# A change to a kernel

A Trainium2 kernel in raw Bass. Each change is traced through the code before it is run; then its result is given, and at the end why.

## The inputs

From the reference program:

~~~python
D_MODEL = 1024
BATCH = 1
SEQ = 512
DEPTH = 1
N_META = 16
M_HEADS = 4
M_HEAD_DIM = D_MODEL // 8
M_WIDTH = M_HEADS * M_HEAD_DIM
M_CHUNK = 64
CONV_WIDTH = 4
A_HEADS = 8
A_HEAD_DIM = D_MODEL // 16
A_WIDTH = A_HEADS * A_HEAD_DIM
KV_RANK = D_MODEL // 8
IDX_HEADS = 4
IDX_DIM = 64
IDX_SCALE = (IDX_HEADS * IDX_DIM) ** -0.5
TOPK_MAX = 256
Q_BLOCK = 128
REL_BUCKETS = 32
REL_MAX_EXACT = 16
REL_MAX_DIST = 128
N_EXPERTS = 16
N_GROUPS = 4
TOPK_EXPERTS = 2
D_EXPERT = D_MODEL // 2
DN_ALPHA = (2 * DEPTH) ** 0.25
DN_BETA = (8 * DEPTH) ** -0.25
IN_SPLITS = (M_WIDTH, M_WIDTH, M_WIDTH, M_WIDTH, M_HEADS, M_HEADS,
             A_WIDTH, KV_RANK, IDX_HEADS * IDX_DIM, IDX_DIM, IDX_HEADS,
             D_MODEL, D_MODEL)
N_IN = sum(IN_SPLITS)
kernel_name = 'hybrid_mlstm_dsa_moe_deepnorm'
_drawn_inputs = setup_inputs
def setup_inputs(seed: int = 0) -> dict:
    key = jax.random.key(seed)
    ks = jax.random.split(key, 26)
    nrm = lambda k, shape, s: jax.random.normal(k, shape, jnp.float32) * s
    gain = lambda k, shape: 1.0 + nrm(k, shape, 0.02)
    L, D, E = DEPTH, D_MODEL, N_EXPERTS
    b_if = jnp.concatenate([nrm(ks[5], (L, M_HEADS), 0.1),
                            jnp.linspace(3.0, 6.0, M_HEADS)[None] + nrm(ks[6], (L, M_HEADS), 0.1)], axis=-1)
    return {
        'x': nrm(ks[0], (BATCH, SEQ, D), 1.0),
        'meta_tokens': nrm(ks[1], (N_META, D), 1.0),
        'ln_in_g': gain(ks[2], (D,)),
        'ln_in_b': nrm(ks[3], (D,), 0.02),
        'w_in': nrm(ks[4], (L, D, N_IN), D ** -0.5),
        'conv_w': nrm(ks[7], (L, CONV_WIDTH, 2 * M_WIDTH), CONV_WIDTH ** -0.5),
        'b_if': b_if,
        'mnorm_g': gain(ks[8], (L, M_WIDTH)),
        'kv_norm_g': gain(ks[9], (L, KV_RANK)),
        'w_uk': nrm(ks[10], (L, A_HEADS, KV_RANK, A_HEAD_DIM), KV_RANK ** -0.5),
        'w_uv': nrm(ks[11], (L, A_HEADS, KV_RANK, A_HEAD_DIM), KV_RANK ** -0.5),
        'w_branch_m': nrm(ks[12], (L, M_WIDTH, D), M_WIDTH ** -0.5),
        'w_branch_a': nrm(ks[13], (L, A_WIDTH, D), A_WIDTH ** -0.5),
        'w_out': nrm(ks[14], (L, D, D), D ** -0.5 * DN_BETA),
        'ln1_g': gain(ks[15], (L, D)),
        'ln1_b': nrm(ks[16], (L, D), 0.02),
        'w_router': nrm(ks[17], (D, E), D ** -0.5),
        'b_router': nrm(ks[18], (E,), 0.01),
        'w_gate': nrm(ks[19], (L, E, D, D_EXPERT), D ** -0.5),
        'w_up': nrm(ks[20], (L, E, D, D_EXPERT), D ** -0.5),
        'w_down': nrm(ks[21], (L, E, D_EXPERT, D), D_EXPERT ** -0.5 * DN_BETA),
        'ln2_g': gain(ks[22], (L, D)),
        'ln2_b': nrm(ks[23], (L, D), 0.02),
        'rel_bias': nrm(ks[24], (REL_BUCKETS, A_HEADS), 0.2),
    }
def setup_inputs(seed=0):
    import zlib
    import numpy as np
    out = dict(_drawn_inputs(seed))
    spreads = {}
    factors = {'mnorm_g': 4.464, 'kv_norm_g': 4.53, 'ln2_g': 2.823, 'ln2_b': 2.909}
    for name, (base, spread) in spreads.items():
        noise = np.random.default_rng([zlib.crc32(name.encode()), seed]).standard_normal(out[name].shape)
        drawn = base * np.exp(spread * noise) if base else spread * noise
        out[name] = jnp.asarray(drawn.astype(out[name].dtype))
    for name, factor in factors.items():
        out[name] = (out[name] * factor).astype(out[name].dtype)
    return out
~~~

## The kernel

This version passes the check below. Parts that the changes do not touch are left out, as marked.

~~~python
import math
from contextlib import ExitStack
import numpy as np
import concourse.bass as bass
from concourse import mybir
F32 = mybir.dt.float32
F32R = mybir.dt.float32r
F16 = mybir.dt.float16
BF16 = mybir.dt.bfloat16
I32 = mybir.dt.int32
U32 = mybir.dt.uint32
ALU = mybir.AluOpType
ACT = mybir.ActivationFunctionType
AX = mybir.AxisListType
P = 128
D = 1024
KC = D // P
S = 512
TT = S // P
META = 16
T = META + S
MH = 4
# ... lines 23 to 29 left out
NE, GROUPS, EG = 16, 4, 4
GW = 32
F = 512
# ... lines 33 to 40 left out
UNIT = 2048
RAW, SPL = 3, 2
MU = 6
MR, MS = 12, 3
TILES_E = S // P
LISTS = TILES_E * NE
NO_TOKEN = 2 * S
STRIP = T
HALF = T // 2
# ... lines 50 to 63 left out
def bcast_rows(ap, n, offset=0):
    return bass.AP(tensor=ap.tensor, offset=ap.offset + offset, ap=[[0, P], [1, n]])
def build(nc, a, onehot, router_const, entries, no_token, slot_numbers, out, h_dram, table_row, negm_row, table_dram, h1_dram, list_dram, y_dram, zero_rows):
    w_in = a["w_in"][0].rearrange("(c p) n -> p c n", p=P)
    with ExitStack() as ctx:
        base = 16640
        def at(name, shape, dtype, kb):
            return nc.alloc_sbuf_tensor_at(name, shape, dtype, offset=base + int(kb * 1024))
        def sem(name):
            return ctx.enter_context(nc.semaphore(name))
# ... lines 74 to 84 left out
        ident = little("ident", [P, P])
# ... lines 86 to 104 left out
        u_tok = little("u_tok", [P, TT + 1, MH])
# ... lines 106 to 117 left out
        total2 = little("total2", [P, TT])
        negmu2 = little("negmu2", [P, TT])
        spread2 = little("spread2", [P, TT])
# ... lines 121 to 126 left out
        rstd1 = little("rstd1", [P, TT])
# ... lines 128 to 131 left out
        weight = little("weight", [P, 2, TT])
# ... lines 133 to 141 left out
        A0 = 62.0
        hT_hi = at("hT_hi", [P, KC, T], F32R, A0)
        hT_lo = at("hT_lo", [P, KC, T], F32R, A0 + 16.5)
        kT = at("kT", [P, MH, T], F32, A0 + 34)
        qT = at("qT", [P, MH, T], F32, A0 + 42.5)
        v_ext = at("v_ext", [P, TT + 1, MH, P + 1], F32, A0 + 51)
        oT = at("oT", [P, MH, S], F32, A0 + 61.5)
        khT = at("khT", [P, AH // 2, T], F32, A0 + 69.5)
        gbc = at("gbc", [P, D], F32, A0 + 69.5)
        bbc = at("bbc", [P, D], F32, A0 + 73.5)
        xm = at("xm", [META, D], F32, A0 + 77.5)
# ... lines 153 to 157 left out
        xn = at("xn", [P, TT, D], F32, A0 + 94)
# ... lines 159 to 165 stand in the diff
        score = at("score", [P, S], F32, A0 + 116.5625)
        smallT = at("smallT", [P, T], F32, A0 + 118.625)
        c_tok = at("c_tok", [P, TT + 1, R], F32, A0 + 120.75)
        cT = at("cT", [P, T], F32, A0 + 123.25)
        mask = at("mask", [P, (TT * (TT + 1) // 2) * P], BF16, A0 + 125.5)
        rows = at("rows", [P, 3, T], F32, A0 + 128)
        negm = at("negm", [P, MH, S], F32, A0 + 134.25)
# ... lines 173 to 193 left out
        h1 = at("h1", [P, TT, D], F32, A0 + 120.5)
# ... lines 195 to 209 left out
        m_hi = [at(f"m_hi{i}", [P, UNIT], F32R, x) for i, x in enumerate((A0 + 8, A0 + 16, A0 + 24))]
        m_lo = [at(f"m_lo{i}", [P, UNIT], F32R, x) for i, x in enumerate((0, 8, 16))]
# ... lines 212 to 215 left out
        hid = at("hid", [P, F], F32, 38)
        hd_hi = at("hd_hi", [P, F // P, P], F32R, 40)
        hd_lo = at("hd_lo", [P, F // P, P], F32R, 42)
        ye = [at(f"ye{i}", [P, D], F32, x) for i, x in enumerate((44, 52))]
        o_xe = at("o_xe", [P, KC, P], F32, 28)
        o_hd = at("o_hd", [P, F // P, P], F32, 40)
        y1 = at("y1", [P, TT, D], F32, A0 + 32)
# ... lines 223 to 229 stand in the diff
        e_scale = at("e_scale", [P, 1], F32, A0 + 144.5 + 1 / 16)
        yl_hi = at("yl_hi", [P, D], F32R, 52)
        yl_lo = at("yl_lo", [P, D], F32R, 32)
        g2 = at("g2", [P, D], F32, A0 + 80)
        b2 = at("b2", [P, D], F32, A0 + 84)
        low = [ctx.enter_context(nc.psum_tensor(f"low{i}", [P, 1024], F32)) for i in range(2)]
        bank = [low[0][:, 0:512], low[0][:, 512:1024], low[1][:, 0:512], low[1][:, 512:1024]]
        wide = [ctx.enter_context(nc.psum_tensor(f"wide{i}", [P, 1024], F32)) for i in range(2)]
        bank += [wide[0][:, 0:512], wide[0][:, 512:1024], wide[1][:, 0:512], wide[1][:, 512:1024]]
        names = """
# ... lines 240 to 246 left out
            wt_done widx_ready idx_done relu_ready relu_used mask_ready
            m_ready ut_done ut_ready
             silu_done conv_done kh_done kh_out vm_done vm_out
            negm_stored negm_loaded st_done md_ready d_ready w_ready
            hn_ready hnt_done hm_ready
# ... lines 252 to 264 stand in the diff
        RS_LATENT, RS_HEADS, RS_1, RS_2 = TT + 1, TT + 2, TT + 2 + MH, 2 * TT + 2 + MH
        x_loaded = [sem(f"x_loaded{i}") for i in range(TT + 1)]
# ... lines 267 to 276 left out
        U_GATE = len(units)
# ... lines 278 to 282 left out
        for half in range(2):
# ... lines 284 to 288 left out
        for half in range(2):
# ... lines 290 to 303 left out
        DOFF = [0, 512, 896, 1152, 1280]
# ... lines 305 to 317 left out
        def expert_unit(e, part):
# ... lines 319 to 322 left out
            half = a["w_down"][0][bass.ds(e, 1), :, (part % 2) * (D // 2):(part % 2 + 1) * (D // 2)]
# ... lines 324 to 330 left out
        def both_halves(t):
# ... lines 332 to 337 stand in the diff
                return bank[4 + i][:, 0:META + P * (qb + 1)]
            return wide[i % 2][:, 512 - META:512 + S]
        block = ctx.enter_context(nc.Block())
        @block.sync
        def _(sp):
            for i in range(TT):
                sp.dma_start(xn[:, i, :], a["x"][0, i * P:(i + 1) * P, :]).then_inc(x_loaded[i], 16)
            sp.dma_start(xm[:, :], a["meta_tokens"]).then_inc(x_loaded[TT], 16)
# ... lines 346 to 371 left out
            for u in range(RAW + 1, U_GATE):
# ... lines 373 to 378 left out
                elif u == 5:
                    sp.wait_ge(q["m_ready"], 1)
                    sp.dma_start(negm_row, rows[64:68, 2, META:T]).then_inc(q["negm_stored"], 16)
            load(U_GATE)
            sp.wait_ge(q["negm_stored"], 16)
            sp.wait_ge(q["kh_done"], AH // 2)
# ... lines 385 to 391 stand in the diff
                              ap=[[FX - 1, P], [1, STRIP]])
                sp.dma_start(strips[:, h, :], src).then_inc(q["strips_loaded"], 16)
            sp.dma_start(y_dram.rearrange("(a p) d -> a p d", p=P),
                         zero_rows.rearrange("(o p) d -> o p d", o=1).to_broadcast([2 * TT, P, D])).then_inc(q["load_late"], 16)
            for u in range(U_GATE + 3, NU):
                load(u)
                if u == U_BR + 2:
                    sp.wait_ge(q["heads_lo"], 2 * MH)
                    for i in range(TT):
                        sp.dma_start(h1[:, i, :], h_dram[i * P:(i + 1) * P, :]).then_inc(q["h_loaded"], 16)
            sp.dma_start(list_dram.rearrange("(p x) o -> p (x o)", p=P), no_token).then_inc(q["late_consts"], 16)
            sp.dma_start(brout[:, :], bcast_rows(a["b_router"], NE)).then_inc(q["late_consts"], 16)
# ... lines 404 to 410 stand in the diff
            sp.dma_start(g1[:, :], bcast_rows(a["ln1_g"][0], D)).then_inc(q["late_consts"], 16)
            sp.dma_start(b1[:, :], bcast_rows(a["ln1_b"][0], D)).then_inc(q["late_consts"], 16)
            def m_load(e, part, slot):
                sp.dma_start(m_raw[slot][:, :].rearrange("p (c n) -> p c n", c=4), expert_unit(e, part)).then_inc(m_loaded[slot], 16)
# ... lines 415 to 425 left out
            with sp.Fori(1, MU * NE // MR - 1) as j:
                for slot in range(MR):
                    e, part = order[MR + slot]
# ... lines 429 to 434 left out
            sp.wait_ge(q["m_lo_ready"], MU * NE - MR + 7)
            sp.wait_ge(q["load_consts"], 16 * 3)
            sp.dma_start(g2[:, :], bcast_rows(a["ln2_g"][0], D)).then_inc(q["load_consts"], 16)
            sp.dma_start(b2[:, :], bcast_rows(a["ln2_b"][0], D)).then_inc(q["load_consts"], 16)
            def results_load():
                for i in range(TT):
                    sp.dma_start(y2[:, i, :], y_dram[S + i * P:S + (i + 1) * P, :]).then_inc(x_loaded[i], 16)
                    sp.dma_start(y1[:, i, :], y_dram[i * P:(i + 1) * P, :]).then_inc(x_loaded[i], 16)
            sp.wait_ge(q["all_scattered"], 1)
            sp.wait_ge(q["m_lo_ready"], MU * NE - MR + 4)
            results_load()
            sp.wait_ge(q["lists_ready"], 5)
# ... lines 447 to 453 stand in the diff
                    sp.wait_ge(q["o_free"], w + 1)
                    sp.sem_inc(q["passed"], 1)
                    for part in range(6):
# ... lines 457 to 466 stand in the diff
# ... lines 467 to 481 left out
            nc.gpsimd.tensor_copy(ident_b[:, :], ident[:, :]).then_inc(q["const_done"], 1)
# ... lines 483 to 499 left out
            step(nc.gpsimd.tensor_copy(fold[:, :], ident[:, 0:NE]))
            for g in range(1, P // GW):
                step(nc.gpsimd.tensor_tensor(fold[:, :], fold[:, :], ident[:, g * GW:g * GW + NE], ALU.add))
            nc.gpsimd.memset(rows[96:100, 2, :], 0.0).then_inc(q["const_done"], 1)
            pool.wait_ge(q["const_done"], 2)
# ... lines 505 to 507 left out
# ... lines 508 to 520 stand in the diff
                pool.wait_ge(q["rstd_ready"], RS_HEADS + h + 1)
            step(nc.gpsimd.memset(ones_f[:, :], 1.0))
            nc.gpsimd.memset(wr[:, :, :], 0.0).then_inc(q["const_done"], 1)
            pool.wait_ge(q["late_consts"], 16 * 10)
            pool.wait_ge(q["p_ready"], 4 * 2 * TT)
            for k in range(2):
                scaled = nc.gpsimd.tensor_tensor(wg[:, :, k * NE:(k + 1) * NE], wr[:, :, 0:NE],
                                                 gb1[:, k, :].rearrange("p (c o) -> p c o", o=1).to_broadcast([P, KC, NE]), ALU.mult)
                if k == 0:
                    step(scaled)
            scaled.then_inc(q["const_done"], 1)
# ... lines 532 to 613 left out
        def _(act):
# ... lines 615 to 738 left out
            act.wait_ge(q["const_done"], 3)
            for n in range(2):
                for t2 in range(2):
                    evac(B_V + 2 * n + t2, v_ext[:, 2 * t2:2 * t2 + 2, 2 * n:2 * n + 2, 0:P])
                split_hi(10 + n)
# ... lines 744 to 750 stand in the diff
            evac(B_O + 1, oT[:, 1, :], ACT.Sigmoid)
# ... lines 752 to 771 stand in the diff
                if h == 1:
# ... lines 773 to 777 left out
            nc.scalar.activation(c_meta[:, :].rearrange("p (i x) -> p i x", i=4), cT[:, 0:32].rearrange("p (o x) -> p o x", o=1).to_broadcast([P, 4, 32]),
                                 ACT.Copy).then_inc(q["side_out"], 1)
# ... lines 780 to 787 left out
            def exps(n):
                w = META + P * (n % TT + 1)
                for i in range(4):
                    slot = 4 * (n % 2) + i
                    act.wait_ge(q["l_ready"], 4 * n + i + 1)
                    nc.scalar.activation(prob[:, slot, 0:w], prob[:, slot, 0:w], ACT.Exp, scale=-1.0, bias=nmax[:, slot:slot + 1],
                                         accum_out=psums[:, slot:slot + 1]).then_inc(q["e_ready"], 1)
# ... lines 795 to 889 left out
            def hd_hi_out(e):
                act.wait_ge(q["hd_done"], e + 1)
                nc.scalar.activation(hd_hi[:, :, :], bank[3][:, :].rearrange("p (c x) -> p c x", c=F // P), ACT.Copy).then_inc(q["hd_hi_ready"], 1)
# ... lines 893 to 920 left out
            hd_hi_out(NE - 2)
# ... lines 922 to 924 left out
            m_split_hi(MU + 3, NE // 2 - 1)
# ... lines 926 to 932 stand in the diff
            act.wait_ge(q["sel_out"], 1)
            act.wait_ge(q["ye_free"], NE)
            for half in range(2):
                act.wait_ge(q["m_used"], MU * NE - 1 + half)
                nc.scalar.activation(yl_hi[:, half * 512:half * 512 + 512], bank[4 + half][:, :], ACT.Copy, scale=e_scale[:, 0:1]).then_inc(q["yl_hi_ready"], 1)
            act.wait_ge(q["lists_ready"], 5)
            over = act.value_load(most[0:1, 0:1], min_val=0, max_val=S)
            with act.If(over > P):
                act.wait_ge(q["ye_free"], NE + 1)
                with act.Fori(0, LISTS - NE) as w:
                    act.wait_ge(q["o_pe"], w * 4 + 1)
                    nc.scalar.activation(o_xe[:, :, :], wide[1][:, :].rearrange("p (c x) -> p c x", c=KC), ACT.Copy).then_inc(q["o_act"], 1)
# ... lines 945 to 947 left out
                    nc.scalar.activation(o_hd[:, :, :], bank[3][:, :].rearrange("p (c x) -> p c x", c=F // P), ACT.Copy).then_inc(q["o_act"], 1)
# ... lines 949 to 958 stand in the diff
            def take(b):
# ... lines 960 to 965 left out
            def product(outp, lhs, rhs, first=True, last=True):
                (lh, ll), (rh, rl) = lhs, rhs
                nc.tensor.matmul(outp, lh, rh, start=first, stop=False)
                nc.tensor.matmul(outp, lh, rl, start=False, stop=False)
                return nc.tensor.matmul(outp, ll, rh, start=False, stop=last)
            def by_channel(outp, u, m, lo, hi):
                wh, wl = has(u)
# ... lines 973 to 976 left out
            def all_tokens(pair, u, m):
                wh, wl = has(u)
                for k in range(KC):
                    for half in range(2):
                        lo = half * HALF
# ... lines 982 to 984 left out
            def by_token(outp, u, m, n, lo, hi):
                wh, wl = has(u)
# ... lines 987 to 1003 left out
            def first_unit(pair, m, k, half):
                lo = half * HALF
# ... lines 1006 to 1030 left out
            def index_scores(n):
                if n:
                    pe.wait_ge(q["relu_ready"], 4 * n)
                for i in range(IH):
                    lo = (i % 2) * 64
# ... lines 1036 to 1081 left out
            for n in range(2):
                by_token(bank[3][:, 256 * n:256 * (n + 1)], 8 + n, 0, 256, 0, P)
                for t2 in range(2):
                    o = take(B_V + 2 * n + t2)
                    for t in range(2):
                        lo = META + (2 * t2 + t) * P
                        mm = by_token(o[:, t * 256:(t + 1) * 256], 8 + n, 0, 256, lo, lo + P)
                    mm.then_inc(q["block_done"], 1)
                    if n == 0 and t2 == 1:
                        pe.wait_ge(q["block_out"], B_V)
# ... lines 1092 to 1111 stand in the diff
                    mm.then_inc(q["st_done"], 1)
                if h == 0:
# ... lines 1114 to 1125 stand in the diff
                        if i % 2:
# ... lines 1127 to 1132 left out
            by_channel(take(B_GATE)[:, :], U_GATE, 0, META, T).then_inc(q["block_done"], 1)
# ... lines 1134 to 1139 left out
            def logits(n, pl):
# ... lines 1141 to 1149 left out
                pair = 2 * g + pl
# ... lines 1151 to 1161 left out
            def fill(k, part):
# ... lines 1163 to 1168 left out
                wh, wl = has(U_GATE + 2 + k // 2)
# ... lines 1170 to 1225 left out
            for half in range(2):
                for br in range(2):
                    u = U_BR + 2 * half + br
                    wh, wl = has(u)
# ... lines 1230 to 1241 left out
            def out_part(half, kh, i):
                u = U_OUT + 2 * half + kh
                wh, wl = has(u)
# ... lines 1245 to 1273 left out
                                 start=True, stop=True).then_inc(q["h1t_used" if i < TT - 1 else "router_done"], 1)
# ... lines 1275 to 1281 stand in the diff
            out_part(1, 0, 1)
# ... lines 1283 to 1310 left out
            def m_unit(u, s, outp, part, x_hi, x_lo):
                pe.wait_ge(q["m_lo_ready"], u)
                wh = m_hi[s][:, :].rearrange("p (c n) -> p c n", c=4)
                wl = m_lo[s][:, :].rearrange("p (c n) -> p c n", c=4)
                for k in range(4):
                    kk = k + 4 * (part or 0)
                    mm = product(outp, (x_hi[:, kk, :], x_lo[:, kk, :]), (wh[:, k, :], wl[:, k, :]),
                                 k == 0 and part != 1, k == 3 and part != 0)
                mm.then_inc(q["m_used"], 1)
# ... lines 1320 to 1324 left out
            def hidden(e):
                pe.wait_ge(q["hid_ready"], e + 1)
                for c in range(F // P):
                    mm = nc.tensor.transpose(bank[3][:, c * P:(c + 1) * P], hid[:, c * P:(c + 1) * P], ident[:, :])
                mm.then_inc(q["hd_done"], 1)
# ... lines 1330 to 1382 left out
            m_unit(u, 1, bank[0][:, :], 0, xe_hi, xe_lo)
            m_unit(u + 1, 2, bank[0][:, :], 1, xe_hi, xe_lo)
            pe.wait_ge(q["hd_lo_ready"], NE - 1)
            pe.wait_ge(q["y_out"], NE - 1)
            m_unit(u + 2, 0, bank[4][:, :], None, hd_hi, hd_lo)
# ... lines 1388 to 1403 stand in the diff
            with pe.If(over > P):
                pe.wait_ge(q["yl_lo_ready"], 2)
                with pe.Fori(0, LISTS - NE) as w:
                    pe.wait_ge(q["o_gathered"], w * 16 + 16)
                    for c in range(KC):
                        mm = nc.tensor.transpose(wide[1][:, c * P:(c + 1) * P], xg[0][:, c * P:(c + 1) * P], ident[:, :])
# ... lines 1410 to 1418 left out
                    pe.wait_ge(q["o_dve"], w + 1)
                    for c in range(F // P):
                        mm = nc.tensor.transpose(bank[3][:, c * P:(c + 1) * P], hid[:, c * P:(c + 1) * P], ident[:, :])
                    mm.then_inc(q["o_pe"], 1)
                    pe.wait_ge(q["o_act"], w * 4 + 3)
                    for half in range(2):
                        for k in range(4):
# ... lines 1426 to 1438 stand in the diff
                    nc.tensor.matmul(o, last_selT[:, i, :], yl_hi[:, half * 512:half * 512 + 512], start=False, stop=False)
# ... lines 1440 to 1446 stand in the diff
            closing_sum(TT - 1)
        @block.vector
        def _(dve):
            step = Chain(dve, q["vec_step"])
            v = nc.vector
            def split_lo(u):
# ... lines 1453 to 1455 left out
                v.tensor_tensor(w_lo[:, u % SPL, :], raw[:, u % RAW, :], w_hi[:, u % SPL, :].bitcast(F32), ALU.subtract).then_inc(q["lo_ready"], 1)
# ... lines 1457 to 1583 left out
            split_lo(11)
# ... lines 1585 to 1597 stand in the diff
            def head_stats(h):
# ... lines 1599 to 1609 left out
            def head_scale(h):
                dve.wait_ge(q["rstd_ready"], RS_HEADS + h + 1)
                step(v.tensor_tensor(v4(hscl)[:, h, :], v4(hscl)[:, h, :], v4(hrec)[:, h, :], ALU.mult))
                for i in range(TT):
                    x = h * TT + i
                    v.tensor_scalar(num[:, i, h, 0:P], num[:, i, h, 0:P], hmv[:, x, 0:1], hscl[:, x:x + 1],
                                    ALU.subtract, ALU.mult).then_inc(q["hn_ready"], 1)
            dve.wait_ge(q["negm_loaded"], 16)
# ... lines 1618 to 1634 stand in the diff
                    head_scale(h - 2)
# ... lines 1636 to 1646 left out
            def biased(n):
                w = META + P * (n % TT + 1)
                for i in range(4):
# ... lines 1650 to 1653 left out
                    v.tensor_tensor_reduce(out=prob[:, slot, 0:w], in0=logits_at(n, i)[:, 0:w],
                                           in1=strips[:, h, STRIP - w:STRIP], scale=-1.0, scalar=3.0e38, op0=ALU.add, op1=ALU.min,
                                           accum_out=nmax[:, slot:slot + 1]).then_inc(q["l_ready"], 1)
# ... lines 1657 to 1661 left out
            def weights(n):
                w = META + P * (n % TT + 1)
                lo = 4 * (n % 2)
# ... lines 1665 to 1723 left out
                v.tensor_tensor(m_lo[n % MS][:, :], (m_spare if is_last(n, j) else m_raw[n % MR])[:, :], m_hi[n % MS][:, :].bitcast(F32), ALU.subtract).then_inc(q["m_lo_ready"], 1)
# ... lines 1725 to 1791 left out
                v.tensor_tensor(hid[:, :], bank[1][:, :], gate[:, :], ALU.mult).then_inc(q["hid_ready"], 1)
            def hd_lo_out(e):
                dve.wait_ge(q["hd_hi_ready"], e + 1)
                v.tensor_tensor(hd_lo[:, :, :], bank[3][:, :].rearrange("p (c x) -> p c x", c=F // P), hd_hi[:, :, :].bitcast(F32), ALU.subtract).then_inc(q["hd_lo_ready"], 1)
# ... lines 1796 to 1805 left out
            def lists_out(e0, e1):
                n = e1 - e0
                dve.wait_ge(q["router_done"], 2 + e1)
                pair = bank[2][:, 2 * e0:2 * e1].rearrange("p (e x) -> p e x", x=2)
# ... lines 1810 to 1881 left out
            hd_lo_out(NE - 2)
            for i in range(3):
                m_split_lo(MU + i, j)
            dve.wait_ge(q["m_lo_ready"], MU * NE - 4)
            v.tensor_tensor(last_sel[:, :, :], count_up[:, :].rearrange("p (o x) -> p o x", o=1).to_broadcast([P, TT, P]),
                            e_rank[:, :].rearrange("p (i o) -> p i o", o=1).to_broadcast([P, TT, P]), ALU.is_equal).then_inc(q["sel_ready"], 1)
# ... lines 1888 to 1907 stand in the diff
            with dve.If(over > P):
                dve.wait_ge(q["lists_loaded"], 16)
                v.tensor_scalar(source_row[:, :], result_row[:, :], S - 1, None, ALU.bitwise_and).then_inc(q["lists_ready"], 1)
                with dve.Fori(0, LISTS - NE) as w:
                    dve.wait_ge(q["o_act"], w * 4 + 2)
                    v.tensor_tensor(hid[:, :], bank[1][:, :], gate[:, :], ALU.mult).then_inc(q["o_dve"], 1)
# ... lines 1914 to 1939 stand in the diff
    from concourse.bass_utils import run_bass_kernel_spmd as run
# ... lines 1941 to 1946 left out
    def const(name, value):
        arrays[name] = value
        return nc.dram_tensor(name, value.shape, mybir.dt.from_np(value.dtype), kind="ExternalInput").ap()
# ... lines 1950 to 1955 left out
    negm_row = nc.dram_tensor("negm_row", (MH, S), F32, kind="Internal").ap()
# ... lines 1957 to 1969 left out
~~~

## The check

Each version is built for the chip and then run in the instruction-level simulator with its race detector on. The run must end, and the outputs must be finite and agree with the reference within bounds. A version can fail by a data race, a semaphore race, a deadlock, NaN or inf, wrong values, a read of memory that it has not written, or a refusal by the build. The simulator fills memory that was never written with NaN and refuses most reads of bytes that still belong to an earlier tile.

## Change 1, to the kernel above

~~~diff
--- before.py
+++ after.py
@@ -159,7 +159,9 @@
         relu = at("relu", [P, IH, S], F32, A0 + 94)
         pre = at("pre", [P, 2, CONV - 1 + T], F32, A0 + 102)
         cacc = at("cacc", [P, 2, T], F32, A0 + 106.25)
-        dw = at("dw", [P, 2, (TT * (TT + 1) // 2) * P + S], F32, A0 + 94)
+        dw = at("dw", [P, 2, (TT * (TT + 1) // 2) * P], F32, A0 + 94)
+        dw_meta = at("dw_meta", [P, S], F32, A0 + 104)
+        negm_meta = at("negm_meta", [P, S], F32, A0 + 106)
         md = at("md", [P, S], F32, A0 + 108)
         qidxT = at("qidxT", [P, IH // 2, S], F32, A0 + 110.5)
         kidx2 = at("kidx2", [P, T], F32, A0 + 114.5)
@@ -223,7 +225,6 @@
         y2 = at("y2", [P, TT, D], F32, A0 + 48)
         last_sel = at("last_sel", [P, TT, P], F32, A0 + 88)
         last_selT = at("last_selT", [P, TT, P], F32R, A0 + 90)
-        second_w = at("second_w", [P, TT, P], F32, A0 + 92)
         ones_f = at("ones_f", [P, P], F32, A0 + 144.5)
         e_rank = at("e_rank", [P, TT], F32, A0 + 144.5)
         e_weight = at("e_weight", [P, TT], F32, A0 + 144.5 + 1 / 32)
@@ -252,13 +253,13 @@
             logits_done l_ready e_ready p_ready  pm_ready ptm_done ptm_ready pv_done ha_ready fill_done fill_out gates_ready
             heads_hi heads_lo
             bm_done ba_done bm_ready y_ready y_hi y_lo
-            z_part h_loaded  vm_ready
+            z_part h_loaded vm_ready meta_loaded
             late_consts z_added h1t_done h1t_used h1t_out h1_ready h1_stored
             wsum_done wsum_ready router_done scores_ready chosen_ready  dest_ready  listed lists_loaded lists_ready
             m_hi_ready m_lo_ready m_used xe_done xe_half_hi xe_half_lo xe_hi_ready xe_lo_ready gate_ready hid_ready hd_done
             hd_hi_ready hd_lo_ready y_out passed pool_move all_scattered
             sel_ready sel_done sel_out yl_hi_ready yl_lo_ready part_ready sum_done
-            combined var2_ready out_ready out_stored
+            var2_ready out_ready out_stored
             o_loaded o_gathered o_pe o_act o_dve o_scattered o_free ye_free
         """.split()
         q = {n: sem(n) for n in names}
@@ -332,6 +333,8 @@
             return t.rearrange("p (x y) -> p x y", x=2)[:, :, 0:HALF]
         def in_halves(t):
             return t.rearrange("p (x y) -> p x y", x=2)
+        def total_of(i):
+            return (wide[1], low[0], low[1], wide[0])[i]
         def logits_at(n, i):
             qb = n % TT
             if qb < TT - 1:
@@ -385,7 +388,7 @@
             sp.dma_start(negm[:, :, :].rearrange("p h s -> p (h s)"), bass.AP(tensor=negm_row.tensor, offset=negm_row.offset, ap=[[0, P], [1, MH * S]])).then_inc(q["negm_loaded"], 16)
             for u in range(U_GATE + 1, U_GATE + 3):
                 load(u)
-            sp.wait_ge(q["st_done"], MH)
+            sp.wait_ge(q["st_done"], MH + 1)
             sp.wait_ge(q["table_stored"], 16)
             for h in range(AH):
                 src = bass.AP(tensor=table_dram.tensor, offset=table_dram.offset + h * P * FX + P - 1,
@@ -404,7 +407,7 @@
             sp.dma_start(rconst[:, :], bcast_rows(router_const, 2 * NE + GROUPS)).then_inc(q["late_consts"], 16)
             sp.dma_start(count_up[:, :], bcast_rows(slot_numbers, P)).then_inc(q["late_consts"], 16)
             sp.dma_start(entry[:, :], entries).then_inc(q["late_consts"], 16)
-            sp.wait_ge(q["const_done"], 5)
+            sp.wait_ge(q["const_done"], 4)
             sp.dma_start(wr[:, :, 0:NE], a["w_router"].rearrange("(c p) n -> p c n", p=P)).then_inc(q["late_consts"], 16)
             sp.dma_start(gb1[:, 0, :], a["ln1_g"][0].rearrange("(c p) -> p c", p=P), allow_slow_non_contiguous=True).then_inc(q["late_consts"], 16)
             sp.dma_start(gb1[:, 1, :], a["ln1_b"][0].rearrange("(c p) -> p c", p=P), allow_slow_non_contiguous=True).then_inc(q["late_consts"], 16)
@@ -447,7 +450,7 @@
             over = sp.value_load(most[0:1, 0:1], min_val=0, max_val=S)
             with sp.If(over > P):
                 sp.wait_ge(q["m_lo_ready"], 6 * NE)
-                sp.wait_ge(q["part_ready"], 2)
+                sp.wait_ge(q["part_ready"], 4)
                 for i in range(2, TT):
                     sp.wait_ge(x_loaded[i], 48)
                 with sp.Fori(0, LISTS - NE) as w:
@@ -457,10 +460,13 @@
                         sp.dma_start(m_raw[part][:, :].rearrange("p (c n) -> p c n", c=4), expert_unit(w & (NE - 1), part)).then_inc(q["o_loaded"], 16)
                 sp.wait_ge(q["all_scattered"], 2)
                 results_load()
-            for i in range(TT):
+            for i in range(TT - 1):
                 sp.wait_ge(q["out_ready"], i + 1)
                 sp.dma_start(out[0, i * P:(i + 1) * P, :], h1[:, i, :]).then_inc(q["out_stored"], 16)
-            sp.wait_ge(q["out_stored"], 16 * TT)
+            for half in range(2):
+                sp.wait_ge(q["out_ready"], TT + half)
+                sp.dma_start(out[0, (TT - 1) * P:TT * P, half * 512:half * 512 + 512], h1[:, TT - 1, half * 512:half * 512 + 512]).then_inc(q["out_stored"], 16)
+            sp.wait_ge(q["out_stored"], 16 * (TT + 1))
         @block.gpsimd
         def _(pool):
             step = Chain(pool, q["pool_step"])
@@ -508,13 +514,12 @@
             pool.wait_ge(q["h_stored"], 16 * TT)
             step(nc.gpsimd.memset(pre[:, :, 0:CONV - 1], 0.0))
             step(nc.gpsimd.memset(v_ext[:, TT, :, :], 0.0))
-            nc.gpsimd.memset(v_ext[:, :, :, P:P + 1], 1.0).then_inc(q["const_done"], 1)
+            step(nc.gpsimd.memset(u_tok[:, 0, 1:2], -1e30))
+            for h in range(MH):
+                step(nc.gpsimd.memset(u_tok[32 * h:32 * h + META, 0, 1:2], 3e38))
+                step(nc.gpsimd.memset(v_ext[32 * h:32 * h + META, TT, h, P:P + 1], 1.0))
+            nc.gpsimd.memset(v_ext[:, 0:TT, :, P:P + 1], 1.0).then_inc(q["const_done"], 1)
             pool.wait_ge(q["const_done"], 3)
-            pool.wait_ge(q["relu_used"], TT - 1)
-            step(nc.gpsimd.memset(dw[:, 0, DOFF[TT]:], 0.0))
-            pool.wait_ge(q["silu_done"], 2 * MH)
-            nc.gpsimd.memset(dw[:, 1, DOFF[TT]:], 0.0).then_inc(q["const_done"], 1)
-            pool.wait_ge(q["const_done"], 4)
             for h in range(MH):
                 pool.wait_ge(q["var_ready"], RS_HEADS + h + 1)
                 nc.gpsimd.tensor_tensor(hscl[:, TT * h:TT * (h + 1)], hvar[:, TT * h:TT * (h + 1)], mhalf[:, 0:TT], ALU.pow).then_inc(q["rstd_ready"], 1)
@@ -744,7 +749,13 @@
                 silu(6 + n)
                 if n == 0:
                     index_relu(2)
-            nc.scalar.activation(v_ext[0:META, TT, :, 0:P], bank[3][0:META, :].rearrange("p (x y) -> p x y", x=MH), ACT.Copy).then_inc(q["vm_ready"], 1)
+            nc.scalar.activation(dw_meta[0:META, :], bank[3][0:META, :], ACT.Copy).then_inc(q["vm_ready"], 1)
+            act.wait_ge(q["vm_ready"], 1)
+            for h in range(MH):
+                act.dma_start(v_ext[32 * h:32 * h + META, TT, h, 0:P], dw_meta[0:META, h * P:(h + 1) * P]).then_inc(q["meta_loaded"], 16)
+            act.wait_ge(q["silu_done"], 2 * MH)
+            act.wait_ge(q["negm_stored"], 16)
+            act.dma_start(negm_meta[:, :], bass.AP(tensor=negm_row.tensor, offset=negm_row.offset, ap=[[S, MH], [0, 32], [1, S]])).then_inc(q["meta_loaded"], 16)
             act.wait_ge(q["m_ready"], 1)
             nc.scalar.activation(rows[64:68, 0, :], rows[64:68, 0, :], ACT.Exp, scale=-1.0).then_inc(q["side_out"], 1)
             evac(B_O, oT[:, 0, :], ACT.Sigmoid)
@@ -752,20 +763,22 @@
             split_hi(U_GATE)
             evac(B_O + 2, oT[:, 2, :], ACT.Sigmoid)
             act.wait_ge(q["ut_ready"], 1)
+            act.wait_ge(q["meta_loaded"], 80)
+            nc.scalar.activation(dw_meta[:, :], negm_meta[:, :], ACT.Exp, bias=u_tok[:, 0, 0:1]).then_inc(q["d_ready"], 1)
             act.wait_ge(q["negm_loaded"], 16)
-            act.wait_ge(q["const_done"], 4)
             for h in range(MH + 1):
                 if h < MH:
                     act.wait_ge(q["md_ready"], h + 1)
                     if h >= 2:
                         act.wait_ge(q["block_done"], B_NUM + 2 * (h - 1))
-                    for j in range(TT):
+                    for j in reversed(range(TT)):
                         u = u_tok[:, 1 + j, h:h + 1]
                         step(nc.scalar.activation(dw[:, h % 2, DOFF[j]:DOFF[j] + P], md[:, j * P:(j + 1) * P], ACT.Exp, bias=u))
                         if j < TT - 1:
-                            step(nc.scalar.activation(dw[:, h % 2, DOFF[j] + P:DOFF[j + 1]], negm[:, h, (j + 1) * P:S], ACT.Exp, bias=u))
-                    nc.scalar.activation(dw[0:META, h % 2, DOFF[TT]:DOFF[TT] + S], negm[0:META, h, :], ACT.Exp,
-                                         bias=u_tok[0:META, 0, h:h + 1]).then_inc(q["d_ready"], 1)
+                            wide_decay = nc.scalar.activation(dw[:, h % 2, DOFF[j] + P:DOFF[j + 1]], negm[:, h, (j + 1) * P:S], ACT.Exp, bias=u)
+                            if j:
+                                step(wide_decay)
+                    wide_decay.then_inc(q["d_ready"], 1)
                 if h == 0:
                     evac(B_O + 3, oT[:, 3, :])
                     split_hi(U_GATE + 1)
@@ -926,7 +939,9 @@
             result_out(0, MU * NE - 4, NE - 1)
             m_split_hi(MU + 4, NE // 2 - 1)
             m_split_hi(MU + 5, NE // 2 - 1)
-            hd_hi_out(NE - 1)
+            for half in range(2):
+                act.wait_ge(q["hd_done"], NE + half)
+                nc.scalar.activation(hd_hi[:, 2 * half:2 * half + 2, :], bank[3 - half][:, 0:2 * P].rearrange("p (c x) -> p c x", c=2), ACT.Copy).then_inc(q["hd_hi_ready"], 1)
             act.wait_ge(q["sel_done"], 1)
             nc.scalar.activation(e_scale[:, :], bank[7][:, 0:1], ACT.Copy)
             nc.scalar.activation(last_selT[:, :, :], bank[6][:, :].rearrange("p (i x) -> p i x", i=TT), ACT.Copy).then_inc(q["sel_out"], 1)
@@ -949,10 +964,10 @@
                     act.wait_ge(q["o_pe"], w * 4 + 4)
                     nc.scalar.activation(ye[0][:, :], wide[0][:, :], ACT.Copy).then_inc(q["o_act"], 1)
             for i in range(TT):
-                act.wait_ge(q["combined"], i + 1)
-                step(nc.scalar.activation(y1[:, i, :], h1[:, i, :], ACT.Copy, accum_out=total2[:, i:i + 1]))
+                act.wait_ge(q["sum_done"], i + 1)
+                step(nc.scalar.activation(y1[:, i, :], total_of(i)[:, :], ACT.Copy, accum_out=total2[:, i:i + 1]))
                 step(nc.scalar.activation(negmu2[:, i:i + 1], total2[:, i:i + 1], ACT.Copy, scale=-1.0 / D))
-                step(nc.scalar.activation(y1[:, i, :], h1[:, i, :], ACT.Square, bias=negmu2[:, i:i + 1], accum_out=spread2[:, i:i + 1]))
+                step(nc.scalar.activation(y1[:, i, :], total_of(i)[:, :], ACT.Square, bias=negmu2[:, i:i + 1], accum_out=spread2[:, i:i + 1]))
                 nc.scalar.activation(var2[:, i:i + 1], spread2[:, i:i + 1], ACT.Copy, scale=1.0 / D, bias=LN_EPS / ALPHA ** 2).then_inc(q["var2_ready"], 1)
         @block.tensor
         def _(pe):
@@ -1092,20 +1107,23 @@
                         index_scores(2)
             channel_unit(10, B_O)
             pe.wait_ge(q["side_out"], 4)
-            for i in range(TT + 1):
-                n, lo = (P, META + (i - 1) * P) if i else (META, 0)
-                nc.tensor.transpose(bank[2][0:n, 320 + 4 * i:324 + 4 * i], rows[64:68, 1, lo:lo + n], ident[64:68, 64:68])
+            for h in range(MH):
+                nc.tensor.matmul(bank[2][32 * h:32 * h + 32, 320:321], rows[64:68, 1, 0:32], ident[64:68, 64 + h:65 + h], start=True, stop=True)
+            for i in range(TT):
+                nc.tensor.transpose(bank[2][:, 324 + 4 * i:328 + 4 * i], rows[64:68, 1, META + i * P:META + (i + 1) * P], ident[64:68, 64:68])
             for i in range(TT):
                 mm = nc.tensor.transpose(bank[2][:, 340 + 4 * i:344 + 4 * i], rows[64:68, 0, META + i * P:META + (i + 1) * P], ident[64:68, 64:68])
             mm.then_inc(q["ut_done"], 1)
             channel_unit(11, B_O + 2)
             pe.wait_ge(q["vm_ready"], 1)
             pe.wait_ge(q["silu_done"], 2 * MH)
+            for h in range(MH):
+                mm = nc.tensor.matmul(bank[4][32 * h:32 * h + 32, :], kT[:, h, 0:32], qT[:, h, META:T], start=True, stop=True)
+            mm.then_inc(q["st_done"], 1)
             for h in range(MH + 1):
                 if h < MH:
                     if h:
-                        pe.wait_ge(q["w_ready"], h)
-                    nc.tensor.matmul(bank[4][0:META, :], kT[:, h, 0:META], qT[:, h, META:T], start=True, stop=True)
+                        pe.wait_ge(q["w_ready"], h + 1)
                     for j in range(TT):
                         o = bank[5][:, :] if j == 0 else bank[6][:, 0:384] if j == 1 else bank[7][:, 0:256] if j == 2 else bank[7][:, 256:384]
                         mm = nc.tensor.matmul(o, kT[:, h, META + j * P:META + (j + 1) * P], qT[:, h, META + j * P:T], start=True, stop=True)
@@ -1114,12 +1132,12 @@
                     by_channel(take(B_EARLY)[:, :], U_GATE, P, META, T).then_inc(q["block_done"], 1)
                 if h:
                     g = h - 1
-                    pe.wait_ge(q["w_ready"], h)
+                    pe.wait_ge(q["w_ready"], h + 1)
                     for i in range(TT):
                         if i % 2 == 0:
                             o = take(B_NUM + 2 * g + i // 2)
                         oo = o[:, (i % 2) * (P + 1):(i % 2 + 1) * (P + 1)]
-                        nc.tensor.matmul(oo, dw[:, g % 2, DOFF[TT] + i * P:DOFF[TT] + (i + 1) * P], v_ext[:, TT, g, :], start=True, stop=False)
+                        nc.tensor.matmul(oo, dw_meta[:, i * P:(i + 1) * P], v_ext[:, TT, g, :], start=True, stop=False)
                         for j in range(i + 1):
                             lo = DOFF[j] + (i - j) * P
                             mm = nc.tensor.matmul(oo, dw[:, g % 2, lo:lo + P], v_ext[:, j, g, :], start=False, stop=(j == i))
@@ -1275,7 +1293,7 @@
             for kh in range(2):
                 for i in range(TT):
                     out_part(0, kh, i)
-            pe.wait_ge(q["const_done"], 6)
+            pe.wait_ge(q["const_done"], 5)
             pe.wait_ge(q["y_ready"], 8)
             nc.tensor.matmul(bank[3][:, 0:KC * GW], ones_f[:, :], wg[:, :, :].rearrange("p c x -> p (c x)"), start=True, stop=True).then_inc(q["wsum_done"], 1)
             out_part(1, 0, 0)
@@ -1388,16 +1406,24 @@
             m_unit(u + 3, 1, bank[5][:, :], None, hd_hi, hd_lo)
             m_unit(u + 4, 2, bank[1][:, :], 0, xe_hi, xe_lo)
             m_unit(u + 5, 0, bank[1][:, :], 1, xe_hi, xe_lo)
+            pe.wait_ge(q["hid_ready"], NE)
+            for half in range(2):
+                for c in range(2):
+                    mm = nc.tensor.transpose(bank[3 - half][:, c * P:(c + 1) * P], hid[:, (2 * half + c) * P:(2 * half + c + 1) * P], ident[:, :])
+                mm.then_inc(q["hd_done"], 1)
             pe.wait_ge(q["sel_ready"], 1)
             for i in range(TT):
                 nc.tensor.transpose(bank[6][:, i * P:(i + 1) * P], last_sel[:, i, :], ident[:, :])
             for i in range(TT):
                 mm = nc.tensor.matmul(bank[7][:, 0:1], last_sel[:, i, :], e_weight[:, i:i + 1], start=(i == 0), stop=(i == TT - 1))
             mm.then_inc(q["sel_done"], 1)
-            hidden(NE - 1)
-            pe.wait_ge(q["hd_lo_ready"], NE)
             pe.wait_ge(q["y_out"], NE)
-            m_unit(u + 6, 1, bank[4][:, :], None, hd_hi, hd_lo)
+            pe.wait_ge(q["m_lo_ready"], u + 6)
+            wh, wl = (t[1][:, :].rearrange("p (c n) -> p c n", c=4) for t in (m_hi, m_lo))
+            for k in range(4):
+                pe.wait_ge(q["hd_lo_ready"], NE + k // 2)
+                mm = product(bank[4][:, :], (hd_hi[:, k, :], hd_lo[:, k, :]), (wh[:, k, :], wl[:, k, :]), k == 0, k == 3)
+            mm.then_inc(q["m_used"], 1)
             m_unit(u + 7, 2, bank[5][:, :], None, hd_hi, hd_lo)
             pe.wait_ge(q["lists_ready"], 5)
             over = pe.value_load(most[0:1, 0:1], min_val=0, max_val=S)
@@ -1426,13 +1452,12 @@
                             mm = nc.tensor.matmul(bank[4 + half][:, :], o_hd[:, k, :], m_raw[4 + half][:, k * 512:(k + 1) * 512], start=(k == 0), stop=(k == 3))
                     mm.then_inc(q["o_pe"], 1)
                 pe.wait_ge(q["o_act"], 4 * (LISTS - NE))
-                for i in range(TT):
-                    pe.wait_ge(x_loaded[i], 80)
+                pe.wait_ge(q["o_dve"], LISTS - NE + 4)
             def closing_sum(i):
-                pair = (wide[1], low[0], low[1], wide[0])[i]
-                pe.wait_ge(x_loaded[i], 48)
+                pair = total_of(i)
+                pe.wait_ge(q["part_ready"], 2 * i + 2)
                 for half in range(2):
-                    nc.tensor.matmul(pair[:, half * 512:half * 512 + 512], second_w[:, i, :], y2[:, i, half * 512:half * 512 + 512], start=True, stop=False)
+                    nc.tensor.matmul(pair[:, half * 512:half * 512 + 512], ident[:, :], y1[:, i, half * 512:half * 512 + 512], start=True, stop=False)
                 for half in range(2):
                     pe.wait_ge(q["yl_lo_ready"], half + 1)
                     o = pair[:, half * 512:half * 512 + 512]
@@ -1440,7 +1465,6 @@
                     mm = nc.tensor.matmul(o, last_selT[:, i, :], yl_lo[:, half * 512:half * 512 + 512], start=False, stop=True)
                 mm.then_inc(q["sum_done"], 1)
             pe.wait_ge(q["sel_out"], 1)
-            pe.wait_ge(q["sel_ready"], 2)
             for i in range(TT - 1):
                 closing_sum(i)
             pe.wait_ge(q["yl_lo_ready"], 2)
@@ -1585,13 +1609,14 @@
             topk(2, R16 // 2, R16)
             mask_out(2)
             dve.wait_ge(q["ut_done"], 1)
-            step(v.tensor_copy(u_tok[0:META, 0, :], bank[2][0:META, 320:324]))
+            dve.wait_ge(q["const_done"], 3)
+            step(v.tensor_tensor(u_tok[:, 0, 0:1], bank[2][:, 320:321], u_tok[:, 0, 1:2], ALU.min))
             step(v.tensor_copy(u_tok[:, 1:, :], bank[2][:, 324:340].rearrange("p (i x) -> p i x", i=TT)))
             v.tensor_copy(em_tok[:, :, :], bank[2][:, 340:356].rearrange("p (i x) -> p i x", i=TT)).then_inc(q["ut_ready"], 1)
             v4 = lambda t: t[:, :].rearrange("p (h i) -> p h i", h=MH)
             def masked_decay(h):
                 if h:
-                    dve.wait_ge(q["d_ready"], h)
+                    dve.wait_ge(q["d_ready"], h + 1)
                 tri = tri_st[:, :].rearrange("p (o x) -> p o x", o=1).to_broadcast([P, TT, P])
                 v.tensor_tensor(md[:, :].rearrange("p (i x) -> p i x", i=TT), negm[:, h, :].rearrange("p (i x) -> p i x", i=TT),
                                 tri, ALU.add).then_inc(q["md_ready"], 1)
@@ -1618,17 +1643,19 @@
             dve.wait_ge(q["silu_done"], 2 * MH)
             masked_decay(0)
             split_lo(12)
+            dve.wait_ge(q["d_ready"], 1)
+            dve.wait_ge(q["st_done"], 1)
+            v.scalar_tensor_tensor(out=dw_meta[:, :], in0=bank[4][:, :], scalar=float(P ** -0.5), in1=dw_meta[:, :], op0=ALU.mult, op1=ALU.mult).then_inc(q["w_ready"], 1)
             for h in range(MH):
-                dve.wait_ge(q["d_ready"], h + 1)
+                dve.wait_ge(q["d_ready"], h + 2)
                 if h + 1 < MH:
                     masked_decay(h + 1)
-                dve.wait_ge(q["st_done"], h + 1)
+                dve.wait_ge(q["st_done"], h + 2)
                 scale = float(P ** -0.5)
                 w = dw[:, h % 2, :]
                 for o, lo, hi in ((bank[5][:, :], 0, 512), (bank[6][:, 0:384], 512, 896), (bank[7][:, 0:384], 896, 1280)):
-                    v.scalar_tensor_tensor(out=w[:, lo:hi], in0=o, scalar=scale, in1=w[:, lo:hi], op0=ALU.mult, op1=ALU.mult)
-                wm = w[0:META, DOFF[TT]:DOFF[TT] + S]
-                v.scalar_tensor_tensor(out=wm, in0=bank[4][0:META, :], scalar=scale, in1=wm, op0=ALU.mult, op1=ALU.mult).then_inc(q["w_ready"], 1)
+                    wd = v.scalar_tensor_tensor(out=w[:, lo:hi], in0=o, scalar=scale, in1=w[:, lo:hi], op0=ALU.mult, op1=ALU.mult)
+                wd.then_inc(q["w_ready"], 1)
                 if h == 0:
                     split_lo(13)
                 if h >= 2:
@@ -1888,20 +1915,23 @@
             for i in range(3, 5):
                 m_split_lo(MU + i, j)
             hidden_out(NE - 1, MU * NE - 2)
-            v.tensor_tensor(second_w[:, :, :], ident[:, :].rearrange("p (o x) -> p o x", o=1).to_broadcast([P, TT, P]),
-                            weight[:, 1, :].rearrange("p (i o) -> p i o", o=1).to_broadcast([P, TT, P]), ALU.mult).then_inc(q["sel_ready"], 2)
-            hd_lo_out(NE - 1)
+            for half in range(2):
+                dve.wait_ge(q["hd_hi_ready"], NE + half)
+                v.tensor_tensor(hd_lo[:, 2 * half:2 * half + 2, :], bank[3 - half][:, 0:2 * P].rearrange("p (c x) -> p c x", c=2),
+                                hd_hi[:, 2 * half:2 * half + 2, :].bitcast(F32), ALU.subtract).then_inc(q["hd_lo_ready"], 1)
             m_split_lo(MU + 5, j)
-            def part(i):
+            def part(i, done, count):
                 dve.wait_ge(x_loaded[i], 48)
-                return v.scalar_tensor_tensor(out=y1[:, i, :], in0=y1[:, i, :], scalar=weight[:, 0, i:i + 1], in1=h1[:, i, :], op0=ALU.mult, op1=ALU.add)
+                v.scalar_tensor_tensor(out=y1[:, i, :], in0=y1[:, i, :], scalar=weight[:, 0, i:i + 1], in1=h1[:, i, :], op0=ALU.mult, op1=ALU.add).then_inc(done, 1)
+                dve.wait_ge(done, count + 1)
+                v.scalar_tensor_tensor(out=y1[:, i, :], in0=y2[:, i, :], scalar=weight[:, 1, i:i + 1], in1=y1[:, i, :], op0=ALU.mult, op1=ALU.add).then_inc(done, 1)
             def last_lo(half):
                 at_half = slice(half * 512, half * 512 + 512)
                 dve.wait_ge(q["yl_hi_ready"], half + 1)
                 v.scalar_tensor_tensor(out=yl_lo[:, at_half], in0=bank[4 + half][:, :], scalar=e_scale[:, 0:1], in1=yl_hi[:, at_half].bitcast(F32),
                                        op0=ALU.mult, op1=ALU.subtract).then_inc(q["yl_lo_ready"], 1)
-            part(0).then_inc(q["part_ready"], 1)
-            part(1).then_inc(q["part_ready"], 1)
+            part(0, q["part_ready"], 0)
+            part(1, q["part_ready"], 2)
             last_lo(0)
             last_lo(1)
             over = dve.value_load(most[0:1, 0:1], min_val=0, max_val=S)
@@ -1914,26 +1944,19 @@
                 for i in range(TT):
                     dve.wait_ge(x_loaded[i], 80)
                 for i in range(2):
-                    part(i).then_inc(q["o_dve"], 1)
-                dve.wait_ge(q["o_dve"], LISTS - NE + 2)
-            def combine(i):
-                dve.wait_ge(q["sum_done"], i + 1)
-                dve.wait_ge(q["part_ready"], i + 1)
-                v.tensor_tensor(h1[:, i, :], (wide[1], low[0], low[1], wide[0])[i][:, :], y1[:, i, :], ALU.add).then_inc(q["combined"], 1)
+                    part(i, q["o_dve"], LISTS - NE + 2 * i)
+                dve.wait_ge(q["o_dve"], LISTS - NE + 4)
             def gain(i):
                 dve.wait_ge(q["var2_ready"], i + 1)
-                step(v.scalar_tensor_tensor(out=h1[:, i, :], in0=h1[:, i, :], scalar=negmu2[:, i:i + 1], in1=g2[:, :], op0=ALU.add, op1=ALU.mult))
+                step(v.scalar_tensor_tensor(out=h1[:, i, :], in0=total_of(i)[:, :], scalar=negmu2[:, i:i + 1], in1=g2[:, :], op0=ALU.add, op1=ALU.mult))
                 dve.wait_ge(q["rstd_ready"], RS_2 + i + 1)
-                v.scalar_tensor_tensor(out=h1[:, i, :], in0=h1[:, i, :], scalar=rstd1[:, i:i + 1], in1=b2[:, :], op0=ALU.mult, op1=ALU.add).then_inc(q["out_ready"], 1)
+                for at_part in ((slice(0, D),) if i < TT - 1 else (slice(0, 512), slice(512, D))):
+                    v.scalar_tensor_tensor(out=h1[:, i, at_part], in0=h1[:, i, at_part], scalar=rstd1[:, i:i + 1], in1=b2[:, at_part],
+                                           op0=ALU.mult, op1=ALU.add).then_inc(q["out_ready"], 1)
+            part(2, q["part_ready"], 4)
+            part(3, q["part_ready"], 6)
             dve.wait_ge(q["load_consts"], 16 * 5)
-            combine(0)
-            part(2).then_inc(q["part_ready"], 1)
-            combine(1)
-            part(3).then_inc(q["part_ready"], 1)
-            gain(0)
-            combine(2)
-            combine(3)
-            for i in range(1, TT):
+            for i in range(TT):
                 gain(i)
 def kernel(**inputs):
     import concourse.bacc as bacc
~~~

### Trace

1. The diff, hunk by hunk.
- `dw` loses its meta tail. `dw_meta` (A0+104) and `negm_meta` (A0+106) are new. `second_w` goes.
- Semaphore names: `meta_loaded` is added and `combined` removed. `total_of` names PSUM pairs.
- SP: `st_done` MH+1, `const_done` 4, `part_ready` 4, and the last output tile in two stores.
- Pool: memsets on `u_tok` and `v_ext`. The two `dw` memsets and their `const_done` increment go.
- ACT: five new DMAs, one exp for all heads' meta part, the `j` order reversed, the last `hd_hi` in halves, final statistics read from PSUM.
- PE: four column-tile matmuls into bank 2 column 320 and four into bank 4. The last hidden transpose is split over banks 3 and 2, and `closing_sum` uses `ident` and `y1`.
- DVE: a min on `u_tok`, shifted counts, two-step `part`, and `gain` from PSUM.

2. Bytes. `dw` is 2*1280*4 = 10240, so A0+94 to 104. `dw_meta` is 2048, to 106, and `negm_meta` runs to 108, where `md` starts. The old `dw` was 14336 bytes, also ending at 108, so later tenants see the same extent.
`relu` covers 94 to 102, `pre` 102 to 106.15 and `cacc` 106.25 to 110.4.

3. Does the first write of `dw_meta` hit live `pre`? It overlaps `pre` slot 1. The write follows `silu(6 + n)` for n = 1 on ACT, the eighth silu. A silu consumes the convolution of `pre`, so the last `pre` reader is finished; the silu body's wait is left out. The `negm_meta` DMA covers `cacc` and waits `silu_done` 2*MH and `negm_stored` 16. Both closed as far as printed.

4. The removed Pool block carried `relu_used` TT-1 to ACT through `const_done` 4. Who now protects `relu` from the first `dw` write? ACT waits `ut_ready` 1 and `md_ready` 1. Both are DVE increments after `topk(2, ...)` and `mask_out(2)`, which need the last score and hence the last relu read. That ordering replaces the lost one.

5. `const_done`: ident_b 1, rows 2, v_ext 3, wr 4, scaled 5. SP waits 4 before loading `wr`, PE waits 5 before `wg`, and DVE and ACT wait 3. Pool waits 3 itself. All match.

6. `v_ext[:, TT]` is zeroed under `step`, then each head's rows 32h to 32h+15 get 1.0 in column P. The final memset covers only `0:TT`. ACT waited `const_done` 3 before its V evacuations, so the DMAs follow the zeroing. For head 3 the rows are 96 to 111, and source and destination are both [16, 128].
The waits reach 4*16 + 16 = 80, the value ACT awaits before overwriting `dw_meta`. That covers both the DMA reads and `negm_meta`'s arrival.

7. Is the `negm_meta` source legal? Its AP is [[S,4],[0,32],[1,S]] against [128,512]: the same 65536 elements in the same order, partition 32h+r receiving row h. The destination's partition is dim 0, as the Trainium skill's SBUF page requires. A repeated source is allowed. Whether the builder insists on equal rank is not printed, so this stays a residual risk.

8. Bias. The matmul for h takes K partitions 64 to 67, M = 32, N = 1, and writes partitions 32h to 32h+31. `ident[64:68, 64+h]` selects row h. The Trainium skill's tensor engine page allows column tiles at 0/32/64/96, and all four use row group 64. Column 320 becomes written on all 128 partitions.
The min with 3e38 keeps meta rows, and with -1e30 turns the others into -1e30, whose exp is 0. Products with `bank[4]` stay finite. In the numerator, K = 128 sees other heads' meta rows, but `v_ext[:, TT, g]` is zero there. The value equals the old one.

9. Can `start=True` break a group? Bank 4 gets four quadrants, each a complete group. Per the Trainium skill's PSUM page, clearing is per bank and quadrant, so the groups are independent. In bank 2 the former transposes stood in the same place, and no accumulation across them is printed.

10. Counts of the head loop. `d_ready`: 1 is meta, head h gives h+2; DVE waits 1, then 2, 3, 4, 5. `masked_decay(1)` waits 2, after head 0 has read `md`. `st_done`: 1 meta, h+2 per head, and SP waits 5. `w_ready`: meta 1, head 0 gives 2; PE waits 2 at h = 1, 3 at h = 2, 5 at h = 4.
With reversed j, the last ACT write is j = 0's wide part, which carries `d_ready`; all others are stepped. j = 3 has no wide part.

11. Could the earlier waits deadlock? ACT waits `negm_stored` before its `side_out` exp. SP issues that store at u == 5, ahead of loads 10 and 11 that ACT's printed splits already used. DVE waits `d_ready` 1 after `split_lo(12)`. ACT needs `B_O + 2`, whose unit 11 was split earlier, and `ut_ready`, already given. No cycle appears.

12. Last expert. `hd_done` gives NE, NE+1, and ACT, DVE and PE wait NE and NE+1 in turn. Bank 3 is free by PE's `hd_lo_ready` NE-1. Bank 2's last printed reader before that, `lists_out`, is earlier on DVE than `hid_ready` NE. `hd_hi` was last read by PE matmuls before these transposes. The inlined unit waits `m_lo_ready` u+6, slot 1, as `m_unit` did, and increments `m_used` once.

13. `part`: part(0) gives `part_ready` 1, waits 1, gives 2; part(1) waits 3, gives 4; parts 2 and 3 reach 8. PE waits 2, 4, 6, 8. In the overflow branch SP waits 4 before reloading. DVE waits 80 on each load, then `o_dve` goes from LISTS-NE to +4, which PE awaits. PE no longer reads `y2`, so its removed load waits are not needed.

14. PSUM at the end. Sum 0 uses banks 6 and 7 after `sel_out`. Sum 2 uses banks 2 and 3 after the PE wait on `hd_lo_ready` NE+1. Sum 3 uses banks 4 and 5 after `yl_lo_ready` 2. ACT reads pair i after `sum_done` i+1, and DVE reads it after `var2_ready` i+1, when ACT's two reads are complete. ACT overwrites `y1` only after PE has read it.
The total includes both weighted results, h1 and the last expert, as before. `h1` is written only after all four parts.

15. `out_ready` is 1, 2, 3, then 4 and 5 for the halves. SP waits 4 and 5, and 16*5 for stores. The halves are disjoint.

16. Every traced suspicion has a closing line. The riskiest new access is the `negm_meta` DMA over `cacc`, closed by `silu_done` 2*MH and read only after `meta_loaded` 80. The rank difference of that DMA and unseen bank users are what is left. A pass is forecast.

Verdict before the run: it passes the check (chance of passing: 82 in 100).

### Result

The version passed the check. It also gave the right result on a Trainium2 chip.

## Why change 1 passed

A near version deadlocked:

~~~text
DeadlockException: Deadlock detected!
simulate(): machine quiescent with 5 timeline(s) still parked — deadlock:
  Core 0: SP waits for PL, PL waits for SP.
  The program has branches, so an instruction said to be still to come may never run.
  Core 0: SP is stuck at I-365 (DMACopy, kernel.py:411): const_done (Sem100) is 4 and must be >= 5. PL I-707 (TensorTensor, kernel.py:532) would add 1, but comes 2 instructions after I-704, where PL is stuck.
  Core 0: PL is stuck at I-704 (EventSemaphore, just before kernel.py:532): late_consts (Sem181) is 80 and must be >= 160. SP I-365 (DMACopy, kernel.py:411) would add 16, but SP is stuck at it; 4 more instructions would add to it.
[cut]
~~~

From that version to this one:

~~~diff
--- before.py
+++ after.py
@@ -408,5 +408,5 @@
             sp.dma_start(count_up[:, :], bcast_rows(slot_numbers, P)).then_inc(q["late_consts"], 16)
             sp.dma_start(entry[:, :], entries).then_inc(q["late_consts"], 16)
-            sp.wait_ge(q["const_done"], 5)
+            sp.wait_ge(q["const_done"], 4)
             sp.dma_start(wr[:, :, 0:NE], a["w_router"].rearrange("(c p) n -> p c n", p=P)).then_inc(q["late_consts"], 16)
             sp.dma_start(gb1[:, 0, :], a["ln1_g"][0].rearrange("(c p) -> p c", p=P), allow_slow_non_contiguous=True).then_inc(q["late_consts"], 16)
@@ -1294,5 +1294,5 @@
                 for i in range(TT):
                     out_part(0, kh, i)
-            pe.wait_ge(q["const_done"], 6)
+            pe.wait_ge(q["const_done"], 5)
             pe.wait_ge(q["y_ready"], 8)
             nc.tensor.matmul(bank[3][:, 0:KC * GW], ones_f[:, :], wg[:, :, :].rearrange("p c x -> p (c x)"), start=True, stop=True).then_inc(q["wsum_done"], 1)
~~~

The easiest place to break was the `const_done` count, because the change deletes the Pool block whose second `dw` memset gave one increment. The increments left are `ident_b` 1, `rows[96:100, 2, :]` 2, `v_ext[:, 0:TT, :, P:P + 1]` 3, `wr` 4 and `scaled` 5. SP must therefore wait for 4 before loading `wr`, and PE for 5 before reading `wg`. The new lines `sp.wait_ge(q["const_done"], 4)` and `pe.wait_ge(q["const_done"], 5)` say exactly that.

The near version kept 5 and 6. Its message shows SP stuck with `const_done` at 4, needing 5. The fifth increment is Pool's I-707, which stands behind I-704, a wait for `late_consts` 160. Only SP's five loads before its wait had counted, 5*16 = 80, and the other five stand at or after stuck I-365. Each side waits for the other. PE's wait for 6 could not have been met either, since only five increments exist; the printed message does not show it.

The deciding rule comes from the code and the message: a threshold must be reachable by increments that do not themselves depend on the waiter's work at or behind that wait. The run on the chip also gave the right result.

The trace in hindsight. The forecast was right. Step 5 decided it: its recount of `const_done`, 1 to 5, is exact, and the near run's value 4 at SP's wait confirms it.

Step 16 is false where it says "Every traced suspicion has a closing line": step 7 left the source's unequal rank as "a residual risk", with no line closing it. The passing build settles that doubt.

Step 3 is incomplete where it says that `dw_meta` overlaps `pre` slot 1: each slot is 531*4 = 2124 bytes, so slot 0 ends 76 bytes past A0+104 and is overlapped too. The same order, after the eighth silu, covers both slots.

Step 3 rested on the left-out silu body, and step 4 on the left-out bodies of `topk` and `mask_out`. The simulator reported no race there. The counts in steps 10, 12, 13 and 15 recount correctly.

To carry over. When a change deletes a block that increments a shared counting semaphore, renumber every later wait on it, and check that the increment each wait needs does not itself wait for work behind that wait.
